# A change to a kernel

A Trainium2 kernel in Tile for eight cores. Each change is traced through the code before it is run; then its result is given, and at the end why.

## The inputs

From the reference program:

~~~python
D_MODEL = 1024
BATCH = 1
SEQ = 1024
DEPTH = 1
D_MIX = D_MODEL
D_PLE = 256
DA = D_MIX // 2
HA = 4
DA_V = DA // HA
DA_QK = DA_V // 2
DB = D_MIX - DA
HB = 16
DB_H = DB // HB
D_IN = 3 * DA + 3 * DB
GRID_W = 64
WIN_R = 8
WIN_C = 16
Q_COLS = 16
K_COLS = 32
ROPE_THETA = 10000.0
EPS = 1e-6
Q_BLOCK = 128
NEG = -1e30
N_GROUPS = 4
EXPERTS_PER_GROUP = 8
N_EXPERTS = N_GROUPS * EXPERTS_PER_GROUP
TOP_K = 2
D_EXPERT = 512
MOE_BLOCK = 128
kernel_name = 'hybrid_diffattn_natten_hmoe_encoder'
_drawn_inputs = setup_float32
def setup_float32(seed: int = 0) -> dict:
    key = jax.random.key(0)
    ks = jax.random.split(key, 25)
    f = jnp.float32
    def nrm(k, shape, scale):
        return jax.random.normal(k, shape, f) * scale
    return {
        'x': nrm(ks[0], (BATCH, SEQ, D_MODEL), 1.0),
        'p': nrm(ks[1], (DEPTH, BATCH, SEQ, D_PLE), 1.0),
        'g_mix': 1.0 + nrm(ks[2], (DEPTH, D_MODEL), 0.02),
        'w_in': nrm(ks[3], (DEPTH, D_MODEL, D_IN), D_MODEL ** -0.5),
        'g_qa': 1.0 + nrm(ks[4], (DEPTH, DA_QK), 0.02),
        'g_ka': 1.0 + nrm(ks[5], (DEPTH, DA_QK), 0.02),
        'lam_q1': nrm(ks[6], (DEPTH, DA_QK), 0.1),
        'lam_k1': nrm(ks[7], (DEPTH, DA_QK), 0.1),
        'lam_q2': nrm(ks[8], (DEPTH, DA_QK), 0.1),
        'lam_k2': nrm(ks[9], (DEPTH, DA_QK), 0.1),
        'g_sub': 1.0 + nrm(ks[10], (DEPTH, DA_V), 0.02),
        'g_qb': 1.0 + nrm(ks[11], (DEPTH, DB_H), 0.02),
        'g_kb': 1.0 + nrm(ks[12], (DEPTH, DB_H), 0.02),
        'rpb': nrm(ks[13], (DEPTH, HB, 2 * WIN_R - 1, 2 * WIN_C - 1), 0.1),
        'w_out': nrm(ks[14], (DEPTH, D_MIX, D_MODEL), D_MIX ** -0.5),
        'g_ffn': 1.0 + nrm(ks[15], (DEPTH, D_MODEL), 0.02),
        'w_rg': nrm(ks[16], (DEPTH, D_MODEL, N_GROUPS), D_MODEL ** -0.5),
        'w_re': nrm(ks[17], (DEPTH, D_MODEL, N_EXPERTS), D_MODEL ** -0.5),
        'w1': nrm(ks[18], (DEPTH, N_EXPERTS, D_MODEL, D_EXPERT), D_MODEL ** -0.5),
        'w3': nrm(ks[19], (DEPTH, N_EXPERTS, D_MODEL, D_EXPERT), D_MODEL ** -0.5),
        'w2': nrm(ks[20], (DEPTH, N_EXPERTS, D_EXPERT, D_MODEL), D_EXPERT ** -0.5),
        'g_plg': 1.0 + nrm(ks[21], (DEPTH, D_MODEL), 0.02),
        'w_plg': nrm(ks[22], (DEPTH, D_MODEL, D_MODEL), D_MODEL ** -0.5),
        'w_ple': nrm(ks[23], (DEPTH, D_PLE, D_MODEL), D_PLE ** -0.5),
        'g_ple': 1.0 + nrm(ks[24], (DEPTH, D_MODEL), 0.02),
    }
def setup_float32(seed=0):
    import zlib
    import numpy as np
    out = dict(_drawn_inputs(seed))
    spreads = {}
    factors = {'g_qa': 2.833,
     'g_ka': 2.73,
     'lam_q1': 2.759,
     'lam_k2': 6.179,
     'g_sub': 3.119,
     'g_qb': 8.0,
     'g_kb': 8.0,
     'rpb': 3.666,
     'g_ffn': 2.73,
     'g_plg': 26.718,
     'g_ple': 25.192}
    for name, (base, spread) in spreads.items():
        noise = np.random.default_rng([zlib.crc32(name.encode()), seed]).standard_normal(out[name].shape)
        drawn = base * np.exp(spread * noise) if base else spread * noise
        out[name] = __import__('jax').numpy.asarray(drawn.astype(out[name].dtype))
    for name, factor in factors.items():
        out[name] = (out[name] * factor).astype(out[name].dtype)
    return out
def setup_inputs():
    return {k: jnp.asarray(v).astype(jnp.bfloat16) for k, v in setup_float32(0).items()}
~~~

## The kernel

This version passes the check below. Parts that the changes do not touch are left out, as marked.

~~~python
import numpy as np
import concourse.bass as bass
import concourse.tile as tile
from concourse import mybir
F32, F16, BF16 = mybir.dt.float32, mybir.dt.float16, mybir.dt.bfloat16
U32, I32 = mybir.dt.uint32, mybir.dt.int32
ACT = mybir.ActivationFunctionType
ALU = mybir.AluOpType
AX = mybir.AxisListType
GROUP = [list(range(8))]
EPS = 1e-6
NEG = -1e30
LAM_INIT = 0.2
# ... lines 14 to 20 left out
def consts():
# ... lines 22 to 24 left out
    rope = np.concatenate([cos, cos, -sin, sin], axis=1).astype(np.float32)
    rope = rope.reshape(8, 128, 128).transpose(1, 0, 2).copy()
# ... lines 27 to 33 left out
    e[31] = np.where(valid, 0.0, NEG)
    import ml_dtypes
    e2 = np.concatenate([e, e], axis=0).reshape(64, 4096).astype(ml_dtypes.bfloat16)
    ident = np.eye(128, dtype=np.float32)
# ... lines 38 to 43 stand in the diff
    rope_d = nc.inline_tensor(rope_np, name="c_rope")
    e2_d = nc.inline_tensor(e2_np, name="c_e2")
    id32_d = nc.inline_tensor(ident_np, name="c_id32")
    id16_d = nc.inline_tensor(ident_np.astype(np.float16), name="c_id16")
    idb_d = nc.inline_tensor(ident_np.astype(ml_dtypes.bfloat16), name="c_idb")
    tri_d = nc.inline_tensor(np.concatenate([tri_np, np.ones((128, 128))], 1).astype(np.float16), name="c_tri")
    out = outs[0]
    import contextlib
    with tc.sbuf_pool(name="keep", bufs=1) as keep, contextlib.ExitStack() as stack, \
            tc.psum_pool(name="psA", bufs=3) as psA, tc.psum_pool(name="psB", bufs=2) as psB:
        def bankA(dt=F32):
            return psA.tile([128, 1024 if dt == F32 else 2048], dt, name="A")
# ... lines 56 to 72 stand in the diff
        wr = keep.tile([128, 8, 36], F32, name="wr")
        gl8 = keep.tile([128, 8], F32, name="gl8")
        iota32 = keep.tile([128, 32], F32, name="iota32")
        iota128 = keep.tile([128, 128], F16, name="iota128")
        tokid = keep.tile([128, 8], F32, name="tokid")
        trash = keep.tile([128, 1], F32, name="trash")
        tri = keep.tile([128, 256], F16, name="tri")
# ... lines 80 to 143 stand in the diff
            T2 = att.tile([65, 2, 1024], F16, name="T2")
            TN = att.tile([97, 4, 1024], F16, name="TN")
# ... lines 146 to 151 stand in the diff
                wraw = pr.tile([128, 8, 448], BF16, name="wraw")
                whi = pr.tile([128, 8, 448], F16, name="whi")
                wlo = pr.tile([128, 8, 384], F16, name="wlo")
                xT = pr.tile([128, 8, 1024], BF16, name="xT")
                nc.scalar.dma_start(out=gm[:], in_=ins["g_mix"][0, :].rearrange("(k p) -> p k", p=128),
                                    allow_slow_non_contiguous=True)
# ... lines 158 to 171 stand in the diff
                rope = pr.tile([128, 8, 128], F32, name="rope")
# ... lines 173 to 206 stand in the diff
                ones = pr.tile([128, 1], BF16, name="ones")
                nc.vector.memset(ones[:], 1.0)
                nc.vector.memset(VD[:, :, 128:130], 1.0)
                nc.vector.memset(VN[:, :, :, 32:34], 1.0)
                nc.vector.memset(T2[64:65, 1, :], 1.0)
                nc.vector.memset(TN[96:97, 2:4, :], 1.0)
                rpT = pr.tile([64, 30], BF16, name="rpT")
                ps = bankB(BF16)
                nc.tensor.transpose(ps[0:64, 0:30], rp[:].rearrange("p a b -> p (a b)"), idb[0:30, 0:30])
                nc.vector.tensor_copy(out=rpT[:], in_=ps[0:64, 0:30])
# ... lines 217 to 236 left out
                for k in range(8):
                    nc.scalar.activation(out=whi[:, k, :], in_=wraw[:, k, :], func=ACT.Copy, scale=gm32[:, k:k + 1])
                    nc.vector.scalar_tensor_tensor(out=wlo[:, k, :], in0=wraw[:, k, 0:384], scalar=gm32[:, k:k + 1],
                                                   in1=whi[:, k, 0:384], op0=ALU.mult, op1=ALU.subtract)
# ... lines 241 to 248 stand in the diff
                        for k in range(8):
                            lt = xT[:, k, ti * 128:ti * 128 + 128]
                            nc.tensor.matmul(ppv[:, t, 0:448], lhsT=lt, rhs=whi[:, k, :], start=k == 0, stop=False)
                            nc.tensor.matmul(ppv[:, t, 0:384], lhsT=lt, rhs=wlo[:, k, :], start=False, stop=k == 7)
                        for k in range(8):
                            nc.tensor.matmul(ppv[:, t, 448:449], lhsT=xs[:, k, t * 128:t * 128 + 128], rhs=ones[:],
                                             start=k == 0, stop=k == 7)
                    sm = prw.tile([128, 64], F32, name="sm")
                    rsx, l0, rx2 = sm[:, 0:2], sm[:, 2:4], sm[:, 4:6]
                    rx2c = sm[:, 8:20].rearrange("p (t s) -> p t s", t=2)
                    ms = sm[:, 20:32].rearrange("p (t s) -> p t s", t=2)
# ... lines 260 to 267 left out
                    nc.vector.tensor_reduce(out=ms[:, :, 0:2], in_=sq[:, :, 0:128].rearrange("p t (g d) -> p t g d", d=64),
                                            axis=AX.X, op=ALU.add)
                    nc.vector.tensor_reduce(out=ms[:, :, 2:6], in_=sq[:, :, 128:256].rearrange("p t (g d) -> p t g d", d=32),
                                            axis=AX.X, op=ALU.add)
# ... lines 272 to 307 left out
                    nc.scalar.copy(out=kn[:, :, :, 1, :], in_=nn[:, :, 2:4, :])
                    nc.gpsimd.tensor_tensor(out=qn[:, :, :, 1, :], in0=nn[:, :, 0:2, :], in1=qn[:, :, :, 0, :], op=ALU.subtract)
                    nc.gpsimd.tensor_tensor(out=kn[:, :, :, 2, :], in0=nn[:, :, 2:4, :], in1=kn[:, :, :, 0, :], op=ALU.subtract)
                    tp = bankA(F16)
                    tpv = tp[:].rearrange("p (s t c) -> p s t c", s=8, t=2)
                    for t in range(2):
                        for s, (a, w) in enumerate([(0, 128), (128, 128), (0, 64), (256, 64), (320, 96), (416, 96), (512, 96), (608, 96)]):
                            nc.tensor.transpose(tpv[0:w, s, t, :], st[:, t, a:a + w], id16[:])
                    cs = slice(b * 256, b * 256 + 256)
                    tq = tp[:].rearrange("p (s c) -> p s c", s=8)
# ... lines 318 to 364 stand in the diff
                    return (kt - i) + (9 if 2 <= i <= 5 else 3)
                pairs = []
                for kt in range(8):
                    il = [i for i in range(8) if lo[i] <= kt <= hi[i]]
                    pairs.append((il[0], il[-1]))
                off = [0]
                for a, z in pairs:
                    off.append(off[-1] + (z - a + 1) * 128)
                PN = smp.tile([128, 2, off[-1]], F16, name="PN")
                for h in range(2):
                    for i in range(8):
                        S = bankA()
# ... lines 377 to 383 left out
                        nc.vector.tensor_tensor_reduce(
                            out=tr[:, 0:n], in0=S[:, 0:n],
                            in1=TQ[:, h, b0:b0 + hi[i] - lo[i] + 1].rearrange("p b a k -> p (b a k)"),
                            scale=1.0, scalar=-3.0e38, op0=ALU.add, op1=ALU.max, accum_out=mf[:, h, i:i + 1])
                    nc.vector.tensor_scalar(out=mneg[:, 1 + h, :], in0=mf[:, h, :], scalar1=-1.0, scalar2=None, op0=ALU.mult)
                    for hf in range(2):
                        mb = bankB()
# ... lines 391 to 394 left out
                    for kt in range(8):
                        a, z = pairs[kt]
                        n = (z - a + 1) * 128
                        S = bankA()
                        for c in range(0, n, 512):
# ... lines 400 to 402 left out
                            for i in range(a + c // 128, a + e // 128):
                                nc.tensor.matmul(S[:, (i - a) * 128:(i - a + 1) * 128],
                                                 lhsT=TQ[:, h, tq_block(i, kt)].rearrange("p a k -> p (a k)"),
                                                 rhs=idb[:], start=False, stop=i == a + e // 128 - 1)
                        nc.scalar.activation(out=PN[:, h, off[kt]:off[kt] + n], in_=S[:, 0:n], func=ACT.Exp)
                for i in range(8):
                    O = bankB()
                    Ov = O[:, 0:68].rearrange("p (h d) -> p h d", h=2)
                    for h in range(2):
                        for kt in range(lo[i], hi[i] + 1):
                            c = off[kt] + (i - pairs[kt][0]) * 128
                            nc.tensor.matmul(Ov[:, h, 0:33], lhsT=PN[:, h, c:c + 128], rhs=VN[:, kt, h, 0:33],
# ... lines 415 to 431 stand in the diff
        osq = own1.tile([128, 4, 128], F32, name="osq")
        nc.scalar.activation(out=osq[:], in_=oA[:], func=ACT.Square)
        st1 = own.tile([128, 32], F32, name="st1")
        nc.vector.tensor_reduce(out=st1[:, 0:4], in_=osq[:], axis=AX.X, op=ALU.add)
        nc.scalar.activation(out=st1[:, 4:8], in_=st1[:, 0:4], func=ACT.Ln, scale=1.0 / 128, bias=epsc[:])
        nc.scalar.activation(out=st1[:, 8:12], in_=st1[:, 4:8], func=ACT.Exp, scale=-0.5)
        nc.vector.tensor_tensor(out=oA[:], in0=oA[:], in1=st1[:, 8:12].unsqueeze(2).to_broadcast([128, 4, 128]), op=ALU.mult)
# ... lines 439 to 448 stand in the diff
        tpv = tp[:].rearrange("p (l k c) -> p l k c", l=2, k=8)
        for l in range(2):
            for k in range(8):
                nc.tensor.transpose(tpv[:, l, k, :], ohl[:, l, k * 128:k * 128 + 128], id16[:])
            (nc.vector.tensor_copy if l else nc.scalar.copy)(out=oT[:, l], in_=tpv[:, l])
        hp = bankA()
        for l in range(2):
            for k in range(8):
                for hf in range(2):
                    nc.tensor.matmul(hp[:, hf * 512:hf * 512 + 512], lhsT=oT[:, l, k, :], rhs=wout[:, k, hf * 512:hf * 512 + 512],
                                     start=l == 0 and k == 0, stop=l == 1 and k == 7)
        h = own.tile([128, 1024], F32, name="h")
        nc.vector.tensor_tensor(out=h[:], in0=hp[:], in1=xown[:], op=ALU.add)
        scr = own.tile([128, 1024], F32, name="scr")
# ... lines 463 to 473 stand in the diff
        nc.vector.tensor_copy(out=xfT[:, 0:4], in_=tp[:, 0:512].rearrange("p (k c) -> p k c", k=4))
        nc.scalar.copy(out=xfT[:, 4:8], in_=tp[:, 512:1024].rearrange("p (k c) -> p k c", k=4))
        lp = bankB()
        for k in range(8):
            nc.tensor.matmul(lp[:, 0:36], lhsT=xfT[:, k, :], rhs=wr[:, k, :], start=k == 0, stop=k == 7)
        lg = own.tile([128, 32], F32, name="lg")
        nc.vector.tensor_copy(out=gl8[:, 0:4], in_=lp[:, 0:4])
        g8 = own.tile([128, 8], F32, name="g8")
        gi = own.tile([128, 8], U32, name="gi")
        nc.vector.max(out=g8[:], in_=gl8[:])
# ... lines 484 to 501 left out
        nc.vector.reciprocal(out=gif[:, 9:10], in_=gif[:, 8:9])
        nc.vector.tensor_tensor(out=gif[:, 10:11], in0=gif[:, 7:8], in1=gif[:, 9:10], op=ALU.mult)
        G1 = own.tile([128, 32], F32, name="G1")
        G2 = own.tile([128, 32], F32, name="G2")
        nc.vector.tensor_scalar(out=G1[:], in0=iota32[:], scalar1=gif[:, 4:5], scalar2=gif[:, 9:10], op0=ALU.is_equal, op1=ALU.mult)
        nc.vector.tensor_scalar(out=G2[:], in0=iota32[:], scalar1=gif[:, 5:6], scalar2=gif[:, 10:11], op0=ALU.is_equal, op1=ALU.mult)
        nc.vector.tensor_tensor(out=G1[:], in0=G1[:], in1=G2[:], op=ALU.add)
        gp = bankB()
        nc.tensor.transpose(gp[0:32, 0:128], G1[:], id32[:])
        GT = own.tile([32, 128], F32, name="GT")
        nc.vector.tensor_copy(out=GT[:], in_=gp[0:32, 0:128])
        GR = own.tile([4, 8, 128], F32, name="GR")
# ... lines 514 to 519 stand in the diff
            nc.tensor.transpose(gp[:, t * 4:t * 4 + 4], GR[:, t, :], id32[0:4, 0:4])
        nc.vector.tensor_copy(out=Gs[:].rearrange("p t e -> p (t e)"), in_=gp[:, 0:32])
        M = own.tile([128, 8, 4], F16, name="M")
        nc.vector.tensor_scalar(out=M[:], in0=Gs[:], scalar1=0.0, scalar2=None, op0=ALU.is_gt)
        cp = bankB()
        cpv = cp[:, 0:32].rearrange("p (t e) -> p t e", e=4)
        nc.tensor.matmul(cpv, lhsT=tri[:, 0:128], rhs=M[:], start=True, stop=False)
        for t in range(7):
            nc.tensor.matmul(cpv[:, t + 1:8], lhsT=tri[:, 128:256], rhs=M[:, t, :].unsqueeze(1).to_broadcast([128, 7 - t, 4]),
# ... lines 529 to 544 left out
        with tc.sbuf_pool(name="ex", bufs=1, side="right") as ex, tc.sbuf_pool(name="exw", bufs=2, side="right") as exw:
# ... lines 546 to 550 left out
            def expert_round():
# ... lines 552 to 563 left out
                for e in range(4):
# ... lines 565 to 584 left out
                    for f in range(4):
                        for hf in range(2):
                            nc.tensor.matmul(yp[:, hf * 512:hf * 512 + 512], lhsT=hT[:, f, :], rhs=W2[e][:, f, hf * 512:hf * 512 + 512],
                                             start=f == 0, stop=f == 3)
                    ys = exw.tile([128, 1024], BF16, name="ys")
                    nc.vector.tensor_scalar(out=ys[:], in0=yp[:], scalar1=info[:, e, 1:2], scalar2=None, op0=ALU.mult)
                    nc.gpsimd.indirect_dma_start(out=acc[:, :], out_offset=bass.IndirectOffsetOnAxis(ap=ids[:, e:e + 1], axis=0),
                                                 in_=ys[:], in_offset=None, compute_op=ALU.add)
            expert_round()
            cnt = nc.values_load(cmaxi[0:1, 0:1], min_val=0, max_val=1024) if hasattr(nc, "values_load") else None
            with tc.If(cnt > 128):
# ... lines 596 to 614 stand in the diff
            for hf in range(2):
                nc.tensor.matmul(zp[:, hf * 512:hf * 512 + 512], lhsT=hnT[:, k, :], rhs=wplg[:, k, hf * 512:hf * 512 + 512],
                                 start=k == 0, stop=k == 7)
        nc.scalar.activation(out=scr[:], in_=zp[:], func=ACT.Tanh, scale=0.5)
        nc.vector.scalar_tensor_tensor(out=scr[:], in0=scr[:], scalar=1.0, in1=pleh[:], op0=ALU.add, op1=ALU.mult)
        ob = own.tile([128, 1024], BF16, name="ob")
        nc.vector.tensor_tensor(out=ob[:], in0=scr[:], in1=h2[:], op=ALU.add)
        oall = nc.dram_tensor("oall", [1024, 1024], BF16)
        mesh.tile_mesh_einops_device(tc, oall[:, :], ob[:], repeat="R p f -> S (R p) f", replica_groups=GROUP)
        nc.sync.dma_start(out=out[0, :, :], in_=oall[:, :])
~~~

## The check

Each version is built for the chip and then run in the instruction-level simulator with its race detector on. The run must end, and the outputs must be finite and agree with the reference within bounds. A version can fail by a data race, a semaphore race, a deadlock, NaN or inf, wrong values, a read of memory that it has not written, or a refusal by the build. The simulator fills memory that was never written with NaN and refuses most reads of bytes that still belong to an earlier tile. Tile gives a tile its slot at its first write; tiles of one tag take their slots in the order in which the code first writes them, while other ready work may be reordered; a deadlock over slots is found when the kernel is built. The race detector takes semaphore waits and drains, with what follows from them, as order. Queue order serves between TensorE's matmuls and transposes, except in the row-tile case below; on another engine it does not order a compute instruction's write after an earlier compute instruction's read, whatever the distance. It also counts as data races, when nothing orders them, two engines on one PSUM bank and 32-partition quadrant, reads included; two matmuls from different row tiles of one tiling mode into one bank and quadrant; and two Pool instructions in which different Q7 cores both read or both write the same 16 partitions, the cores being counted from each operand's start partition. A wait on an engine's compute instruction covers its earlier compute instructions. Most reads of SBUF or PSUM bytes last written under another tensor's name are refused, padding included.

## Change 1, to the kernel above

~~~diff
--- before.py
+++ after.py
@@ -38,6 +38,7 @@
     tri = np.triu(np.ones((128, 128), np.float32))
     return rope, e2, ident, tri
 def kernel(tc, ins, outs):
+    from concourse.kernels.custom_comms import mesh
     nc = tc.nc
     rope_np, e2_np, ident_np, tri_np = consts()
     import ml_dtypes
@@ -56,17 +57,23 @@
         def bankB(dt=F32):
             return psB.tile([128, 512 if dt == F32 else 1024], dt, name="B")
         pid = nc.partition_id()
-        send = keep.tile([128, 8, 192], F32, name="send")
+        midc = tc.sbuf_pool(name="mid", bufs=1, side="right")
+        mid = midc.__enter__()
+        sendD = mid.tile([128, 8, 128], F32, name="sendD")
+        sendN = mid.tile([128, 8, 64], F32, name="sendN")
+        recvD = mid.tile([128, 8, 128], F32, name="recvD")
+        recvN = mid.tile([128, 8, 64], F32, name="recvN")
         id16 = keep.tile([128, 128], F16, name="id16")
         idb = keep.tile([128, 128], BF16, name="idb")
         id32 = keep.tile([128, 128], F32, name="id32")
         epsc = keep.tile([128, 1], F32, name="epsc")
         nc.vector.memset(epsc[:], EPS)
-        wout = keep.tile([128, 8, 1024], BF16, name="wout")
+        nc.scalar.preload_act_table_set("natural_log_exp_and_others")
+        wout = mid.tile([128, 8, 1024], BF16, name="wout")
         W1 = [keep.tile([128, 8, 512], BF16, name=f"W1_{e}") for e in range(4)]
-        W3 = [keep.tile([128, 8, 512], BF16, name=f"W3_{e}") for e in range(3)]
+        W3 = [keep.tile([128, 8, 512], BF16, name=f"W3_{e}") for e in range(2)]
         pleh = keep.tile([128, 1024], F32, name="pleh")
-        xown = keep.tile([128, 1024], BF16, name="xown")
+        xown = mid.tile([128, 1024], BF16, name="xown")
         gffn = keep.tile([128, 1024], BF16, name="gffn")
         gplg = keep.tile([128, 1024], BF16, name="gplg")
         gsub = keep.tile([128, 128], F32, name="gsub")
@@ -80,64 +87,65 @@
         lamt = keep.tile([128, 8], F32, name="lamt")
         xf_all = nc.dram_tensor("xf_all", [1024, 1024], F16)
         acc = nc.dram_tensor("acc", [1152, 1024], BF16)
-        def late_loads():
-            with tc.sbuf_pool(name="ld", bufs=1, side="right") as ld:
-                nc.sync.dma_start(out=wout[:], in_=ins["w_out"][0].rearrange("(k p) c -> p k c", p=128))
-                nc.sync.dma_start(out=xown[:], in_=ins["x"][0, bass.ds(pid * 128, 128), :])
-                zt = ld.tile([128, 1024], BF16, name="zt")
-                nc.gpsimd.memset(zt[:], 0.0)
-                for r in range(9):
-                    nc.gpsimd.dma_start(out=acc[r * 128:r * 128 + 128, :], in_=zt[:])
-                nc.gpsimd.dma_start(out=tri[:], in_=tri_d[:, :])
-                nc.gpsimd.dma_start(out=gffn[:], in_=ins["g_ffn"][0:1, :].partition_broadcast(128))
-                nc.gpsimd.dma_start(out=gplg[:], in_=ins["g_plg"][0:1, :].partition_broadcast(128))
-                gple = ld.tile([128, 1024], BF16, name="gple")
-                nc.gpsimd.dma_start(out=gple[:], in_=ins["g_ple"][0:1, :].partition_broadcast(128))
-                gs = ld.tile([128, 128], BF16, name="gs")
-                nc.gpsimd.dma_start(out=gs[:], in_=ins["g_sub"][0:1, :].partition_broadcast(128))
-                nc.gpsimd.tensor_scalar(out=gsub[:], in0=gs[:], scalar1=1.0 - LAM_INIT, scalar2=None, op0=ALU.mult)
-                wrb = ld.tile([128, 8, 36], BF16, name="wrb")
-                nc.gpsimd.dma_start(out=wrb[:, :, 0:4], in_=ins["w_rg"][0].rearrange("(k p) c -> p k c", p=128))
-                nc.gpsimd.dma_start(out=wrb[:, :, 4:36], in_=ins["w_re"][0].rearrange("(k p) c -> p k c", p=128))
-                nc.gpsimd.tensor_copy(out=wr[:], in_=wrb[:])
-                lv = ld.tile([128, 4, 64], BF16, name="lv")
-                for j, nm in enumerate(["lam_q1", "lam_k1", "lam_q2", "lam_k2"]):
-                    nc.gpsimd.dma_start(out=lv[:, j, :], in_=ins[nm][0:1, :].partition_broadcast(128))
-                lpr = ld.tile([128, 2, 64], F32, name="lpr")
-                for j in range(2):
-                    nc.gpsimd.tensor_tensor(out=lpr[:, j, :], in0=lv[:, 2 * j, :], in1=lv[:, 2 * j + 1, :], op=ALU.mult)
-                nc.vector.tensor_reduce(out=lamt[:, 0:2], in_=lpr[:], axis=AX.X, op=ALU.add)
-                nc.scalar.activation(out=lamt[:, 2:4], in_=lamt[:, 0:2], func=ACT.Exp)
-                nc.vector.tensor_tensor(out=lamt[:, 4:5], in0=lamt[:, 3:4], in1=lamt[:, 2:3], op=ALU.subtract)
-                nc.vector.tensor_scalar(out=lamt[:, 5:6], in0=lamt[:, 4:5], scalar1=-LAM_INIT, scalar2=None, op0=ALU.add)
-                nc.vector.memset(gl8[:], -1.0e30)
-                nc.gpsimd.iota(iota32[:], pattern=[[1, 32]], base=0, channel_multiplier=0, allow_small_or_imprecise_dtypes=True)
-                nc.gpsimd.iota(iota128[:], pattern=[[1, 128]], base=0, channel_multiplier=0, allow_small_or_imprecise_dtypes=True)
-                nc.gpsimd.iota(tokid[:], pattern=[[128, 8]], base=0, channel_multiplier=1, allow_small_or_imprecise_dtypes=True)
-                nc.gpsimd.iota(trash[:], pattern=[[0, 1]], base=1024, channel_multiplier=1, allow_small_or_imprecise_dtypes=True)
-                pown = ld.tile([128, 256], BF16, name="pown")
-                nc.sync.dma_start(out=pown[:], in_=ins["p"][0, 0, bass.ds(pid * 128, 128), :])
-                wple = ld.tile([128, 2, 1024], BF16, name="wple")
-                nc.sync.dma_start(out=wple[:], in_=ins["w_ple"][0].rearrange("(k p) c -> p k c", p=128))
-                pT = ld.tile([128, 2, 128], BF16, name="pT")
-                ps = bankB(BF16)
-                for k in range(2):
-                    nc.tensor.transpose(ps[:, k * 128:k * 128 + 128], pown[:, k * 128:k * 128 + 128], idb[:])
-                nc.vector.tensor_copy(out=pT[:].rearrange("p k c -> p (k c)"), in_=ps[:, 0:256])
-                pp = bankA()
-                for k in range(2):
-                    for hf in range(2):
-                        nc.tensor.matmul(pp[:, hf * 512:hf * 512 + 512], lhsT=pT[:, k, :], rhs=wple[:, k, hf * 512:hf * 512 + 512],
-                                         start=k == 0, stop=k == 1)
-                nc.scalar.activation(out=pleh[:], in_=pp[:], func=ACT.Square, accum_out=lamt[:, 6:7])
-                nc.scalar.activation(out=lamt[:, 6:7], in_=lamt[:, 6:7], func=ACT.Ln, scale=1.0 / 1024, bias=epsc[:])
-                nc.scalar.activation(out=lamt[:, 7:8], in_=lamt[:, 6:7], func=ACT.Exp, scale=-0.5)
-                nc.vector.tensor_scalar(out=lamt[:, 7:8], in0=lamt[:, 7:8], scalar1=0.5, scalar2=None, op0=ALU.mult)
-                nc.vector.scalar_tensor_tensor(out=pleh[:], in0=pp[:], scalar=lamt[:, 7:8], in1=gple[:], op0=ALU.mult, op1=ALU.mult)
-                for e in range(4):
-                    nc.sync.dma_start(out=W1[e][:], in_=ins["w1"][0, e].rearrange("(k p) f -> p k f", p=128))
-                for e in range(3):
-                    nc.sync.dma_start(out=W3[e][:], in_=ins["w3"][0, e].rearrange("(k p) f -> p k f", p=128))
+        zt = mid.tile([128, 1024], BF16, name="zt")
+        gple = mid.tile([128, 1024], BF16, name="gple")
+        pown = mid.tile([128, 256], BF16, name="pown")
+        wple = mid.tile([128, 2, 1024], BF16, name="wple")
+        def small_loads():
+            nc.gpsimd.memset(zt[:], 0.0)
+            nc.gpsimd.dma_start(out=tri[:], in_=tri_d[:, :])
+            gs = mid.tile([128, 128], BF16, name="gs")
+            nc.gpsimd.dma_start(out=gs[:], in_=ins["g_sub"][0:1, :].partition_broadcast(128))
+            nc.gpsimd.tensor_scalar(out=gsub[:], in0=gs[:], scalar1=1.0 - LAM_INIT, scalar2=None, op0=ALU.mult)
+            wrb = mid.tile([128, 8, 36], BF16, name="wrb")
+            nc.gpsimd.dma_start(out=wrb[:, :, 0:4], in_=ins["w_rg"][0].rearrange("(k p) c -> p k c", p=128))
+            nc.gpsimd.dma_start(out=wrb[:, :, 4:36], in_=ins["w_re"][0].rearrange("(k p) c -> p k c", p=128))
+            nc.gpsimd.tensor_copy(out=wr[:], in_=wrb[:])
+            lv = mid.tile([128, 4, 64], BF16, name="lv")
+            for j, nm in enumerate(["lam_q1", "lam_k1", "lam_q2", "lam_k2"]):
+                nc.gpsimd.dma_start(out=lv[:, j, :], in_=ins[nm][0:1, :].partition_broadcast(128))
+            nc.gpsimd.dma_start(out=gffn[:], in_=ins["g_ffn"][0:1, :].partition_broadcast(128))
+            nc.gpsimd.dma_start(out=gplg[:], in_=ins["g_plg"][0:1, :].partition_broadcast(128))
+            nc.gpsimd.dma_start(out=gple[:], in_=ins["g_ple"][0:1, :].partition_broadcast(128))
+            nc.gpsimd.iota(iota32[:], pattern=[[1, 32]], base=0, channel_multiplier=0, allow_small_or_imprecise_dtypes=True)
+            nc.gpsimd.iota(iota128[:], pattern=[[1, 128]], base=0, channel_multiplier=0, allow_small_or_imprecise_dtypes=True)
+            nc.gpsimd.iota(tokid[:], pattern=[[128, 8]], base=0, channel_multiplier=1, allow_small_or_imprecise_dtypes=True)
+            nc.gpsimd.iota(trash[:], pattern=[[0, 1]], base=1024, channel_multiplier=1, allow_small_or_imprecise_dtypes=True)
+            lpr = mid.tile([128, 2, 64], F32, name="lpr")
+            for j in range(2):
+                nc.gpsimd.tensor_tensor(out=lpr[:, j, :], in0=lv[:, 2 * j, :], in1=lv[:, 2 * j + 1, :], op=ALU.mult)
+            nc.vector.memset(gl8[:], -1.0e30)
+            nc.sync.dma_start(out=xown[:], in_=ins["x"][0, bass.ds(pid * 128, 128), :])
+            nc.sync.dma_start(out=pown[:], in_=ins["p"][0, 0, bass.ds(pid * 128, 128), :])
+            nc.sync.dma_start(out=wple[:], in_=ins["w_ple"][0].rearrange("(k p) c -> p k c", p=128))
+            nc.sync.dma_start(out=wout[:], in_=ins["w_out"][0].rearrange("(k p) c -> p k c", p=128))
+            for e in range(4):
+                nc.sync.dma_start(out=W1[e][:], in_=ins["w1"][0, e].rearrange("(k p) f -> p k f", p=128))
+            for e in range(2):
+                nc.sync.dma_start(out=W3[e][:], in_=ins["w3"][0, e].rearrange("(k p) f -> p k f", p=128))
+            for r in range(9):
+                nc.sync.dma_start(out=acc[r * 128:r * 128 + 128, :], in_=zt[:])
+            return lpr
+        def embedding(lpr):
+            nc.vector.tensor_reduce(out=lamt[:, 0:2], in_=lpr[:], axis=AX.X, op=ALU.add)
+            nc.scalar.activation(out=lamt[:, 2:4], in_=lamt[:, 0:2], func=ACT.Exp)
+            nc.vector.tensor_tensor(out=lamt[:, 4:5], in0=lamt[:, 3:4], in1=lamt[:, 2:3], op=ALU.subtract)
+            nc.vector.tensor_scalar(out=lamt[:, 5:6], in0=lamt[:, 4:5], scalar1=-LAM_INIT, scalar2=None, op0=ALU.add)
+            pT = mid.tile([128, 2, 128], BF16, name="pT")
+            ps = bankB(BF16)
+            for k in range(2):
+                nc.tensor.transpose(ps[:, k * 128:k * 128 + 128], pown[:, k * 128:k * 128 + 128], idb[:])
+            nc.vector.tensor_copy(out=pT[:].rearrange("p k c -> p (k c)"), in_=ps[:, 0:256])
+            pp = bankA()
+            for k in range(2):
+                for hf in range(2):
+                    nc.tensor.matmul(pp[:, hf * 512:hf * 512 + 512], lhsT=pT[:, k, :], rhs=wple[:, k, hf * 512:hf * 512 + 512],
+                                     start=k == 0, stop=k == 1)
+            nc.scalar.activation(out=pleh[:], in_=pp[:], func=ACT.Square, accum_out=lamt[:, 6:7])
+            nc.scalar.activation(out=lamt[:, 6:7], in_=lamt[:, 6:7], func=ACT.Ln, scale=1.0 / 1024, bias=epsc[:])
+            nc.scalar.activation(out=lamt[:, 7:8], in_=lamt[:, 6:7], func=ACT.Exp, scale=-0.5)
+            nc.vector.tensor_scalar(out=lamt[:, 7:8], in0=lamt[:, 7:8], scalar1=0.5, scalar2=None, op0=ALU.mult)
+            nc.vector.scalar_tensor_tensor(out=pleh[:], in0=pp[:], scalar=lamt[:, 7:8], in1=gple[:], op0=ALU.mult, op1=ALU.mult)
         nlam = lamt[:, 5:6]
         with tc.sbuf_pool(name="att", bufs=1, side="right") as att:
             T1 = att.tile([128, 2, 1024], F16, name="T1")
@@ -146,6 +154,8 @@
             VD = att.tile([128, 8, 258], F16, name="VD")
             VN = att.tile([128, 8, 2, 34], F16, name="VN")
             TQ = att.tile([128, 2, 12, 2, 64], BF16, name="TQ")
+            mneg = att.tile([128, 3, 8], F16, name="mneg")
+            mf = att.tile([128, 2, 8], F32, name="mf")
             with tc.sbuf_pool(name="pr", bufs=1, side="right") as pr, tc.sbuf_pool(name="prw", bufs=2, side="right") as prw:
                 gm = pr.tile([128, 8], BF16, name="gm")
                 gm32 = pr.tile([128, 8], F32, name="gm32")
@@ -158,14 +168,16 @@
                 w_in = ins["w_in"][0, :, :].rearrange("(k p) c -> p k c", p=128)
                 offs = [(pid * 64, 64), (pid * 64 + 512, 64), (pid * 64 + 1536, 64), (pid * 64 + 2048, 64),
                         ((pid // 2) * 128 + 1024, 128), (pid * 64 + 2560, 64)]
-                c0 = 0
                 engs = [nc.sync, nc.scalar]
-                for n, (o, w) in enumerate(offs):
-                    engs[n % 2].dma_start(out=wraw[:, :, c0:c0 + w], in_=w_in[:, :, bass.ds(o, w)])
-                    c0 += w
-                for t in range(8):
-                    nc.sync.dma_start_transpose(out=xT[:, :, t * 128:(t + 1) * 128],
-                                                in_=ins["x"][0, t * 128:(t + 1) * 128, :])
+                for kh in range(2):
+                    c0 = 0
+                    for n, (o, w) in enumerate(offs):
+                        engs[n % 2].dma_start(out=wraw[:, kh * 4:kh * 4 + 4, c0:c0 + w],
+                                              in_=w_in[:, kh * 4:kh * 4 + 4, bass.ds(o, w)])
+                        c0 += w
+                    for t in range(kh, 8 if kh else 1):
+                        nc.sync.dma_start_transpose(out=xT[:, :, t * 128:(t + 1) * 128],
+                                                    in_=ins["x"][0, t * 128:(t + 1) * 128, :])
                 nc.gpsimd.dma_start(out=id16[:], in_=id16_d[:, :])
                 nc.gpsimd.dma_start(out=idb[:], in_=idb_d[:, :])
                 nc.gpsimd.dma_start(out=id32[:], in_=id32_d[:, :])
@@ -173,34 +185,34 @@
                 nc.scalar.dma_start(out=rope[:], in_=rope_d[:, :, :])
                 e2 = pr.tile([64, 64, 64], BF16, name="e2")
                 nc.scalar.dma_start(out=e2[:].rearrange("p a b -> p (a b)"), in_=e2_d[:, :])
-                gains = pr.tile([128, 4, 64], BF16, name="gains")
+                gains = pr.tile([128, 2, 64], BF16, name="gains")
                 for j, nm in enumerate(["g_qa", "g_ka"]):
                     nc.gpsimd.dma_start(out=gains[:, j, :], in_=ins[nm][0:1, :].partition_broadcast(128))
-                    for hf in range(2):
-                        nc.gpsimd.dma_start(out=gains[:, 2 + j, hf * 32:hf * 32 + 32],
-                                            in_=ins[nm][0:1, (1 - hf) * 32:(2 - hf) * 32].partition_broadcast(128))
-                gnb = pr.tile([128, 4, 32], BF16, name="gnb")
+                gnb = pr.tile([128, 2, 32], BF16, name="gnb")
                 for j, nm in enumerate(["g_qb", "g_kb"]):
-                    for hf in range(2):
-                        nc.gpsimd.dma_start(out=gnb[:, 2 * j + hf, :], in_=ins[nm][0:1, :].partition_broadcast(128))
+                    nc.gpsimd.dma_start(out=gnb[:, j, :], in_=ins[nm][0:1, :].partition_broadcast(128))
                 rp = pr.tile([30, 2, 32], BF16, name="rp")
                 nc.gpsimd.memset(rp[:], 1.0)
                 rps = ins["rpb"][0, bass.ds(pid * 2, 2), :, :].rearrange("h r c -> (h r) c")
                 for j in range(2):
-                    nc.gpsimd.dma_start(out=rp[:, j, 0:31], in_=rps)
+                    nc.scalar.dma_start(out=rp[:, j, 0:31], in_=rps)
+                lpr = small_loads()
                 gn = pr.tile([128, 4, 32], F32, name="gn")
-                nc.vector.tensor_scalar(out=gn[:, 0:2, :], in0=gnb[:, 0:2, :], scalar1=32 ** -0.5, scalar2=None, op0=ALU.mult)
-                nc.vector.tensor_copy(out=gn[:, 2:4, :], in_=gnb[:, 2:4, :])
-                g32 = pr.tile([128, 4, 64], F32, name="g32")
-                for j, s in enumerate([0.125, 1.0, 0.125, 1.0]):
-                    nc.vector.tensor_scalar(out=g32[:, j, :], in0=gains[:, j, :], scalar1=s, scalar2=None, op0=ALU.mult)
+                for j in range(2):
+                    nc.gpsimd.tensor_scalar(out=gn[:, j, :], in0=gnb[:, 0, :], scalar1=32 ** -0.5, scalar2=None, op0=ALU.mult)
+                    nc.gpsimd.tensor_copy(out=gn[:, 2 + j, :], in_=gnb[:, 1, :])
+                g32 = pr.tile([128, 2, 64], F32, name="g32")
+                for j, s in enumerate([0.125, 1.0]):
+                    nc.gpsimd.tensor_scalar(out=g32[:, j, :], in0=gains[:, j, :], scalar1=s, scalar2=None, op0=ALU.mult)
                 Ct = pr.tile([128, 8, 2, 64], F32, name="Ct")
                 St = pr.tile([128, 8, 2, 64], F32, name="St")
                 for j in range(2):
                     nc.gpsimd.tensor_tensor(out=Ct[:, :, j, :], in0=rope[:, :, 0:64],
                                             in1=g32[:, j, :].unsqueeze(1).to_broadcast([128, 8, 64]), op=ALU.mult)
-                    nc.gpsimd.tensor_tensor(out=St[:, :, j, :], in0=rope[:, :, 64:128],
-                                            in1=g32[:, 2 + j, :].unsqueeze(1).to_broadcast([128, 8, 64]), op=ALU.mult)
+                    for hf in range(2):
+                        nc.gpsimd.tensor_tensor(
+                            out=St[:, :, j, hf * 32:hf * 32 + 32], in0=rope[:, :, 64 + hf * 32:96 + hf * 32],
+                            in1=g32[:, j, 32 - hf * 32:64 - hf * 32].unsqueeze(1).to_broadcast([128, 8, 32]), op=ALU.mult)
                 cst6 = pr.tile([128, 6], F32, name="cst6")
                 nc.vector.memset(cst6[:, 0:2], 1.0 / 64)
                 nc.vector.memset(cst6[:, 2:6], 1.0 / 32)
@@ -241,8 +253,8 @@
                 for b in range(4):
                     pp = bankA()
                     ppv = pp[:].rearrange("p (t c) -> p t c", t=2)
-                    xs = prw.tile([128, 8, 256], BF16, name="xs")
-                    nc.gpsimd.tensor_tensor(out=xs[:], in0=xT[:, :, b * 256:b * 256 + 256],
+                    xs = pr.tile([128, 8, 256], BF16, name="xs")
+                    nc.vector.tensor_tensor(out=xs[:], in0=xT[:, :, b * 256:b * 256 + 256],
                                             in1=xT[:, :, b * 256:b * 256 + 256], op=ALU.mult)
                     for t in range(2):
                         ti = b * 2 + t
@@ -318,47 +330,15 @@
                     nc.vector.tensor_copy(out=T1[:, :, cs], in_=tq[:, 0:2, :])
                     nc.scalar.copy(out=T2[0:64, :, cs], in_=tq[0:64, 2:4, :])
                     nc.scalar.copy(out=TN[0:96, :, cs], in_=tq[0:96, 4:8, :])
-            late_loads()
-            late1 = stack.enter_context(tc.sbuf_pool(name="late1", bufs=1))
-            W3.append(late1.tile([128, 8, 512], BF16, name="W3_3"))
-            nc.sync.dma_start(out=W3[3][:], in_=ins["w3"][0, 3].rearrange("(k p) f -> p k f", p=128))
-            W2 = [late1.tile([128, 4, 1024], BF16, name=f"W2_{e}") for e in range(4)]
-            for e in range(4):
+            late1 = stack.enter_context(tc.sbuf_pool(name="late1", bufs=1, reuse_waits="tile"))
+            for e in range(2, 4):
+                W3.append(late1.tile([128, 8, 512], BF16, name=f"W3_{e}"))
+                nc.sync.dma_start(out=W3[e][:], in_=ins["w3"][0, e].rearrange("(k p) f -> p k f", p=128))
+            W2 = [late1.tile([128, 4, 1024], BF16, name=f"W2_{e}") for e in range(3)]
+            for e in range(3):
                 nc.sync.dma_start(out=W2[e][:], in_=ins["w2"][0, e].rearrange("(k p) f -> p k f", p=128))
-            with tc.sbuf_pool(name="sm", bufs=1, side="right") as smp, tc.sbuf_pool(name="smw", bufs=2, side="right") as smw:
-                mneg = smp.tile([128, 3, 8], F16, name="mneg")
-                mf = smp.tile([128, 2, 8], F32, name="mf")
+            with tc.sbuf_pool(name="sm", bufs=1, side="right", reuse_waits="tile") as smp, tc.sbuf_pool(name="smw", bufs=2, side="right", reuse_waits="tile") as smw:
                 PT = smp.tile([128, 8, 1024], F16, name="PT")
-                for i in range(8):
-                    S = bankA()
-                    for hf in range(2):
-                        nc.tensor.matmul(S[:, hf * 512:hf * 512 + 512], lhsT=T1[:, 0, i * 128:i * 128 + 128],
-                                         rhs=T1[:, 1, hf * 512:hf * 512 + 512], start=True, stop=True)
-                    nc.vector.tensor_reduce(out=mneg[:, 0, i:i + 1], in_=S[:], axis=AX.X, op=ALU.max, negate=True)
-                for hf in range(2):
-                    mb = bankB()
-                    for i in range(4):
-                        nc.tensor.matmul(mb[64:65, i * 128:i * 128 + 128], lhsT=mneg[:, 0, hf * 4 + i:hf * 4 + i + 1],
-                                         rhs=id16[:], start=True, stop=True)
-                    nc.vector.tensor_copy(out=T2[64:65, 0, hf * 512:hf * 512 + 512], in_=mb[64:65, :])
-                for kt in range(8):
-                    S = bankA()
-                    for hf in range(2):
-                        o = S[:, hf * 512:hf * 512 + 512]
-                        nc.tensor.matmul(o, lhsT=T1[:, 1, kt * 128:kt * 128 + 128], rhs=T1[:, 0, hf * 512:hf * 512 + 512],
-                                         start=True, stop=False)
-                        nc.tensor.matmul(o, lhsT=T2[:, 1, kt * 128:kt * 128 + 128], rhs=T2[:, 0, hf * 512:hf * 512 + 512],
-                                         start=False, stop=True)
-                    nc.scalar.activation(out=PT[:, kt, :], in_=S[:], func=ACT.Exp)
-                for i in range(8):
-                    O = bankB()
-                    for kt in range(8):
-                        lt = PT[:, kt, i * 128:i * 128 + 128]
-                        nc.tensor.matmul(O[:, 0:129], lhsT=lt, rhs=VD[:, kt, 0:129], start=kt == 0, stop=False)
-                        nc.tensor.matmul(O[:, 0:128], lhsT=lt, rhs=VD[:, kt, 130:258], start=False, stop=kt == 7)
-                    rc = smw.tile([128, 1], F32, name="rc")
-                    nc.vector.reciprocal(out=rc[:], in_=O[:, 128:129])
-                    nc.scalar.activation(out=send[:, i, 0:128], in_=O[:, 0:128], func=ACT.Copy, scale=rc[:])
                 lo = [0, 0, 0, 1, 2, 3, 4, 4]
                 hi = [3, 3, 4, 5, 6, 7, 7, 7]
                 def tq_block(i, kt):
@@ -415,17 +395,49 @@
                                              start=kt == lo[i], stop=kt == hi[i])
                     rc = smw.tile([128, 2], F32, name="rcn")
                     nc.vector.reciprocal(out=rc[:], in_=Ov[:, :, 32])
-                    nc.vector.tensor_tensor(out=send[:, i, 128:192].rearrange("p (h d) -> p h d", h=2), in0=Ov[:, :, 0:32],
+                    nc.vector.tensor_tensor(out=sendN[:, i, :].rearrange("p (h d) -> p h d", h=2), in0=Ov[:, :, 0:32],
                                             in1=rc[:].unsqueeze(2).to_broadcast([128, 2, 32]), op=ALU.mult)
-        from concourse.kernels.custom_comms import mesh
+                mesh.tile_mesh_alltoall_device(tc, recvN[:], sendN[:], "R P S F -> S P R F", replica_groups=GROUP)
+                for i in range(8):
+                    S = bankA()
+                    for hf in range(2):
+                        nc.tensor.matmul(S[:, hf * 512:hf * 512 + 512], lhsT=T1[:, 0, i * 128:i * 128 + 128],
+                                         rhs=T1[:, 1, hf * 512:hf * 512 + 512], start=True, stop=True)
+                    nc.vector.tensor_reduce(out=mneg[:, 0, i:i + 1], in_=S[:], axis=AX.X, op=ALU.max, negate=True)
+                for hf in range(2):
+                    mb = bankB()
+                    for i in range(4):
+                        nc.tensor.matmul(mb[64:65, i * 128:i * 128 + 128], lhsT=mneg[:, 0, hf * 4 + i:hf * 4 + i + 1],
+                                         rhs=id16[:], start=True, stop=True)
+                    nc.vector.tensor_copy(out=T2[64:65, 0, hf * 512:hf * 512 + 512], in_=mb[64:65, :])
+                for kt in range(8):
+                    S = bankA()
+                    for hf in range(2):
+                        o = S[:, hf * 512:hf * 512 + 512]
+                        nc.tensor.matmul(o, lhsT=T1[:, 1, kt * 128:kt * 128 + 128], rhs=T1[:, 0, hf * 512:hf * 512 + 512],
+                                         start=True, stop=False)
+                        nc.tensor.matmul(o, lhsT=T2[:, 1, kt * 128:kt * 128 + 128], rhs=T2[:, 0, hf * 512:hf * 512 + 512],
+                                         start=False, stop=True)
+                    nc.scalar.activation(out=PT[:, kt, :], in_=S[:], func=ACT.Exp)
+                for i in range(8):
+                    O = bankB()
+                    for kt in range(8):
+                        lt = PT[:, kt, i * 128:i * 128 + 128]
+                        nc.tensor.matmul(O[:, 0:129], lhsT=lt, rhs=VD[:, kt, 0:129], start=kt == 0, stop=False)
+                        nc.tensor.matmul(O[:, 0:128], lhsT=lt, rhs=VD[:, kt, 130:258], start=False, stop=kt == 7)
+                    rc = smw.tile([128, 1], F32, name="rc")
+                    nc.vector.reciprocal(out=rc[:], in_=O[:, 128:129])
+                    nc.scalar.activation(out=sendD[:, i, :], in_=O[:, 0:128], func=ACT.Copy, scale=rc[:])
+                embedding(lpr)
         own = stack.enter_context(tc.sbuf_pool(name="own", bufs=1))
         ctx2 = tc.sbuf_pool(name="own1", bufs=1, side="right")
         own1 = ctx2.__enter__()
+        W2.append(own.tile([128, 4, 1024], BF16, name="W2_3"))
+        nc.sync.dma_start(out=W2[3][:], in_=ins["w2"][0, 3].rearrange("(k p) f -> p k f", p=128))
         wplg = own.tile([128, 8, 1024], BF16, name="wplg")
         nc.sync.dma_start(out=wplg[:], in_=ins["w_plg"][0].rearrange("(k p) c -> p k c", p=128))
-        recv = own1.tile([128, 8, 192], F32, name="recv")
-        mesh.tile_mesh_alltoall_device(tc, recv[:], send[:], "R P S F -> S P R F", replica_groups=GROUP)
-        rv = recv[:].rearrange("p (h m) f -> p h m f", m=2)
+        mesh.tile_mesh_alltoall_device(tc, recvD[:], sendD[:], "R P S F -> S P R F", replica_groups=GROUP)
+        rv = recvD[:].rearrange("p (h m) f -> p h m f", m=2)
         oA = own1.tile([128, 4, 128], F32, name="oA")
         nc.vector.scalar_tensor_tensor(out=oA[:], in0=rv[:, :, 1, 0:128], scalar=nlam, in1=rv[:, :, 0, 0:128],
                                        op0=ALU.mult, op1=ALU.add)
@@ -439,10 +451,10 @@
         nc.vector.tensor_tensor(out=oA[:], in0=oA[:], in1=gsub[:].unsqueeze(1).to_broadcast([128, 4, 128]), op=ALU.mult)
         ohl = own1.tile([128, 2, 1024], F16, name="ohl")
         nc.scalar.copy(out=ohl[:, 0, 0:512].rearrange("p (h d) -> p h d", h=4), in_=oA[:])
-        nc.scalar.copy(out=ohl[:, 0, 512:1024].rearrange("p (h d) -> p h d", h=8), in_=recv[:, :, 128:192])
+        nc.scalar.copy(out=ohl[:, 0, 512:1024].rearrange("p (h d) -> p h d", h=8), in_=recvN[:])
         nc.vector.tensor_tensor(out=ohl[:, 1, 0:512].rearrange("p (h d) -> p h d", h=4), in0=oA[:],
                                 in1=ohl[:, 0, 0:512].rearrange("p (h d) -> p h d", h=4), op=ALU.subtract)
-        nc.vector.tensor_tensor(out=ohl[:, 1, 512:1024].rearrange("p (h d) -> p h d", h=8), in0=recv[:, :, 128:192],
+        nc.vector.tensor_tensor(out=ohl[:, 1, 512:1024].rearrange("p (h d) -> p h d", h=8), in0=recvN[:],
                                 in1=ohl[:, 0, 512:1024].rearrange("p (h d) -> p h d", h=8), op=ALU.subtract)
         oT = own1.tile([128, 2, 8, 128], F16, name="oT")
         tp = bankA(F16)
@@ -463,11 +475,11 @@
         nc.scalar.activation(out=scr[:], in_=h[:], func=ACT.Square, accum_out=st1[:, 12:13])
         nc.scalar.activation(out=st1[:, 13:14], in_=st1[:, 12:13], func=ACT.Ln, scale=1.0 / 1024, bias=epsc[:])
         nc.scalar.activation(out=st1[:, 14:15], in_=st1[:, 13:14], func=ACT.Exp, scale=-0.5)
-        xf = own.tile([128, 1024], F32, name="xf")
+        xf = own.tile([128, 1024], F32, name="xf", tag="xf")
         nc.vector.scalar_tensor_tensor(out=xf[:], in0=h[:], scalar=st1[:, 14:15], in1=gffn[:], op0=ALU.mult, op1=ALU.mult)
-        xf16 = own.tile([128, 1024], F16, name="xf16")
+        xf16 = own.tile([128, 1024], F16, name="xf16", tag="xf16")
         nc.scalar.copy(out=xf16[:], in_=xf[:])
-        xfT = own.tile([128, 8, 128], F32, name="xfT")
+        xfT = own.tile([128, 8, 128], F32, name="xfT", tag="xfT")
         tp = bankA()
         for k in range(8):
             nc.tensor.transpose(tp[:, k * 128:k * 128 + 128], xf[:, k * 128:k * 128 + 128], id32[:])
@@ -514,6 +526,7 @@
         mesh.tile_mesh_einops_device(tc, GR[:], GT[:], rearrange="R (S e) t -> S e R t", replica_groups=GROUP)
         mesh.tile_mesh_einops_device(tc, xf_all[:, :], xf16[:], repeat="R p f -> S (R p) f", replica_groups=GROUP)
         ctx2.__exit__(None, None, None)
+        midc.__exit__(None, None, None)
         Gs = own.tile([128, 8, 4], F32, name="Gs")
         gp = bankB()
         for t in range(8):
@@ -596,19 +609,19 @@
                 with tc.For_i(0, 7, 1):
                     nc.vector.tensor_scalar(out=slot16[:], in0=slot16[:], scalar1=-128.0, scalar2=None, op0=ALU.add)
                     expert_round()
-        moe = own.tile([128, 1024], BF16, name="moe")
+        moe = own.tile([128, 1024], BF16, name="moe", tag="xf16")
         mesh.tile_mesh_reducescatter_device(tc, moe[:], acc[0:1024, :], "R (S p) f -> S p f", replica_groups=GROUP)
         h2 = h
         nc.vector.tensor_tensor(out=h2[:], in0=h[:], in1=moe[:], op=ALU.add)
         nc.scalar.activation(out=scr[:], in_=h2[:], func=ACT.Square, accum_out=st1[:, 16:17])
         nc.scalar.activation(out=st1[:, 17:18], in_=st1[:, 16:17], func=ACT.Ln, scale=1.0 / 1024, bias=epsc[:])
         nc.scalar.activation(out=st1[:, 18:19], in_=st1[:, 17:18], func=ACT.Exp, scale=-0.5)
-        hn = own.tile([128, 1024], F16, name="hn")
+        hn = own.tile([128, 1024], F16, name="hn", tag="xf")
         nc.vector.scalar_tensor_tensor(out=hn[:], in0=h2[:], scalar=st1[:, 18:19], in1=gplg[:], op0=ALU.mult, op1=ALU.mult)
         tp = bankA(F16)
         for k in range(8):
             nc.tensor.transpose(tp[:, k * 128:k * 128 + 128], hn[:, k * 128:k * 128 + 128], id16[:])
-        hnT = own.tile([128, 8, 128], F16, name="hnT")
+        hnT = own.tile([128, 8, 128], F16, name="hnT", tag="xfT")
         nc.vector.tensor_copy(out=hnT[:].rearrange("p k c -> p (k c)"), in_=tp[:, 0:1024])
         zp = bankA()
         for k in range(8):
~~~

### Trace

1. Hunks in order.
 - The `mesh` import moves to the top of `kernel`.
 - `send` is split into `sendD`/`sendN`, with `recvD`/`recvN`, in a new right-side pool `mid`. `wout` and `xown` move there, `W3` in `keep` shrinks to two tiles, and an activation table preload is added.
 - `late_loads` becomes `small_loads` (called inside `pr`) and `embedding` (called at the end of `sm`). The `acc` zero fills move to the sync queue.
 - `mneg`, `mf` move to `att`.
 - The `wraw` loads are split in two halves of k, with the x transposes between them.
 - `gains`, `gnb`, `g32` shrink; `gn`, `g32`, `St` are built on GpSimd; `rp` is loaded from the scalar queue.
 - `xs` moves to `pr` with one buffer and to VectorE.
 - `late1` holds W3_2, W3_3 and three W2 tiles; `reuse_waits="tile"` appears on three pools.
 - The neighbourhood attention now runs before the dense one, with its own all-to-all.
 - `W2_3` goes to `own`; readers use `recvD`/`recvN`.
 - Tags `xf`, `xf16`, `xfT` are shared with `hn`, `moe`, `hnT`; `mid` closes after `ctx2`.

2. Split loads. Does every byte of `wraw` and `xT` get written? For kh=0, k 0:4 receives six pieces of widths 64, 64, 64, 64, 128, 64, so c0 ends at 448. For kh=1, k 4:8 receives the same. Transposes: `range(kh, 8 if kh else 1)` gives t=0, then t=1..7. All eight blocks are written, all from the sync queue, so there is one transposing stream. Covered.

3. Gains. The old St factor for half hf was the gain slice `(1 - hf) * 32`, scaled 0.125 or 1.0. The new one reads `g32[:, j, 32 - hf * 32:64 - hf * 32]`: hf=0 gives 32:64, hf=1 gives 0:32. Rope columns are 64:96 and 96:128. The values match. `gn[:, j]` for j=0,1 is q scaled by 32**-0.5 and `gn[:, 2 + j]` is k; the old layout held q twice, then k twice. Same values. All these GpSimd operands are in SBUF and start at partition 0, so each core stays on its own 16 partitions.

4. `rp`. The GpSimd memset of 1.0 covers [30,2,32], then the two scalar-queue DMAs fill columns 0:31. They overlap the memset through one tile, so Tile supplies the wait. GpSimd needs nothing from the scalar queue before that memset, so there is no cycle.

5. `xs` with one buffer. Trip b=0: VectorE writes it and 16 one-column matmuls read it. Trip b=1: the write waits for those matmuls. They need only `ones` and `xs`, plus the `pp` bank, for which psA has three slots. Trip b=3 waits on b=2 alike. Nothing closes a loop. The squares are bf16 on either engine.

6. `acc`. Could zero fills on sync land after the indirect accumulates on GpSimd? The DMA page of the Trainium skill says queues do not order DMAs, so the order must come from a semaphore. Both name `acc`, and Tile tracks write-after-write per tensor; `oall`, written by a mesh call and read by `nc.sync.dma_start(out=out[0, :, :], in_=oall[:, :])`, rests on the same tracking. `zt` is memset on GpSimd first and read by nine sync DMAs. All nine blocks, 1152 rows, are zeroed.

7. Moved names. `lpr` is written by GpSimd in `small_loads` and read in `embedding`. `pown`, `wple`, `gple` are loaded in `small_loads` and read in `embedding`. `lamt[:, 5:6]`, read as `nlam`, is written in `embedding`, which precedes the `oA` instruction. `pleh` is read near the end. `idb` is loaded in `pr`. `epsc` is memset at the start. Every read has an earlier write under its own name.

8. Reordered attention. The neighbourhood part writes `mneg[:, 1 + h, :]` and reads its own rows; the dense part writes `mneg[:, 0, i:i+1]` for i=0..7 and then transposes it. `T2[64:65, 0]` is written in two halves before the K=65 matmuls; `T2[64:65, 1]` was memset in `pr`. `PT` for kt=0..7 is written before `O` for i=0 reads all eight. `lo`, `hi` now stand before their uses. The 128-row and 65-row matmuls accumulate in the same bank as one group with start on the first. Both have operands starting at partition 0, so neither lies in a separate row tile.

9. PSUM. Tags A (three slots of two banks) and B (two of one) total eight banks, as before. `embedding` takes one B, then one A; each is evacuated by instructions that need no further slot. `pp` is read last by `scalar_tensor_tensor`, which needs `lamt[:, 7:8]`, computed from its own Square. No slot wait can cycle.

10. Communication. `sendN` is written for i=0..7 as `p (h d)` with h=2, d=32, width 64, then sent; `sendD` at width 128. `rv` views `recvD` as h=4, m=2, and `recvN` is copied to eight blocks of 64. These are the old columns 0:128 and 128:192. Could the early exchange meet a peer still transposing? The hang page of the Trainium skill warns of transposes beside remote writes; Tile serializes transposes against collectives and remote sends on a core. Across cores, each peer's exchange needs all of its own projections first. How the mesh call announces readiness is not printed.

11. Lifetimes. On the right side `mid` opens before `att`, `pr`, `sm` and `own1`; `ctx2.__exit__` precedes `midc.__exit__`, so closing is nested. The last reads of `wout` and `xown` (output projection and `h`) come before. Tiles created in `mid` while `pr` is open resemble `gm = pr.tile` after `prw` is open: `pr` must grow under an already opened pool on the same side, in the code that passes.

12. Space, bytes per partition.
 - `keep`: W1 32768, W3 16384, `pleh` 4096, `gffn` and `gplg` 4096, identities 1024, the rest 2720, in all about 61088.
 - `mid`: exchange buffers 12288, `wout` 16384, `xown`, `zt`, `gple` 6144, `pown` 512, `wple` 4096, `gs` 256, `wrb` 576, `lv`, `lpr`, `pT` 1536: 41792.
 - `att`: 4096+4096+8192+4128+1088+6144+128 = 27872.
 - `late1`: 5 × 8192 = 40960.
 - `sm`: `PT` 16384; `PN` has 3+4+5+6+6+5+4+3 = 36 blocks of 128, so 18432.

 The sum is 206528 against about 212992. That leaves 6464 for `smw`: the two reciprocal tags take about 128, and `tr`, on an unprinted line, spans at most 640 columns; two fp32 buffers would be 5120. The total is then 211776, which fits by 1216.

13. The `pr` phase: 61088 + 41792 + 27872 + printed `pr` tiles of about 63168 make 193920. This leaves 19072 for `prw` and unprinted tiles. The old printed figure is 189760, so growth is 4160. Lines 260 to 267 and 272 to 307 are left out, so this total cannot be formed. It stays the largest uncertainty.

14. Shared tags in `own`. `moe` (2048) takes the `xf16` slot after the gather has read it; `hn` (2048 of 4096) takes the `xf` slot after its transposes; `hnT` takes `xfT` after the router matmuls. Each new tile is written whole before its read, and no older tile is read after. `W2` indices 0..2 are in `late1`, and 3 is appended before the experts; `W3` gets 2 and 3 in order.

15. Waits on reuse. `late1` loads on sync wait for `pr` tiles to be released; nothing behind them on sync is needed by `pr`. `W2_3` and `wplg` wait for the attention pools, whose work needs no later sync DMA. The exact effect of `reuse_waits="tile"` is not printed; its name keeps a wait per reused tile.

16. Weighing: no certain fault is found. The riskiest new access is the zero fill of `acc` on another queue, closed by Tile's tracking of the tensor. Tight space would be the next candidate, as a build refusal. The forecast is a pass.

Verdict before the run: it passes the check (chance of passing: 77 in 100).

### Result

The version passed the check.

## Why change 1 passed

A near version was refused by the build:

~~~text
ValueError: Not enough space for pool "sm" with 34 kb per partition, max_allocated=0 in MemoryType.SB. There was 32.15625 kb per partition left
Pool allocated at kernel.py:364
~~~

From that version to this one (the hunks that bear on the fault; 6 others are left out):

~~~diff
--- before.py
+++ after.py
@@ -58,8 +58,10 @@
             return psB.tile([128, 512 if dt == F32 else 1024], dt, name="B")
         pid = nc.partition_id()
-        sendD = keep.tile([128, 8, 128], F32, name="sendD")
-        sendN = keep.tile([128, 8, 64], F32, name="sendN")
-        recvD = keep.tile([128, 8, 128], F32, name="recvD")
-        recvN = keep.tile([128, 8, 64], F32, name="recvN")
+        midc = tc.sbuf_pool(name="mid", bufs=1, side="right")
+        mid = midc.__enter__()
+        sendD = mid.tile([128, 8, 128], F32, name="sendD")
+        sendN = mid.tile([128, 8, 64], F32, name="sendN")
+        recvD = mid.tile([128, 8, 128], F32, name="recvD")
+        recvN = mid.tile([128, 8, 64], F32, name="recvN")
         id16 = keep.tile([128, 128], F16, name="id16")
         idb = keep.tile([128, 128], BF16, name="idb")
@@ -68,9 +70,9 @@
         nc.vector.memset(epsc[:], EPS)
         nc.scalar.preload_act_table_set("natural_log_exp_and_others")
-        wout = keep.tile([128, 8, 1024], BF16, name="wout")
+        wout = mid.tile([128, 8, 1024], BF16, name="wout")
         W1 = [keep.tile([128, 8, 512], BF16, name=f"W1_{e}") for e in range(4)]
         W3 = [keep.tile([128, 8, 512], BF16, name=f"W3_{e}") for e in range(2)]
         pleh = keep.tile([128, 1024], F32, name="pleh")
-        xown = keep.tile([128, 1024], BF16, name="xown")
+        xown = mid.tile([128, 1024], BF16, name="xown")
         gffn = keep.tile([128, 1024], BF16, name="gffn")
         gplg = keep.tile([128, 1024], BF16, name="gplg")
@@ -333,6 +335,6 @@
                 W3.append(late1.tile([128, 8, 512], BF16, name=f"W3_{e}"))
                 nc.sync.dma_start(out=W3[e][:], in_=ins["w3"][0, e].rearrange("(k p) f -> p k f", p=128))
-            W2 = [late1.tile([128, 4, 1024], BF16, name=f"W2_{e}") for e in range(4)]
-            for e in range(4):
+            W2 = [late1.tile([128, 4, 1024], BF16, name=f"W2_{e}") for e in range(3)]
+            for e in range(3):
                 nc.sync.dma_start(out=W2[e][:], in_=ins["w2"][0, e].rearrange("(k p) f -> p k f", p=128))
             with tc.sbuf_pool(name="sm", bufs=1, side="right", reuse_waits="tile") as smp, tc.sbuf_pool(name="smw", bufs=2, side="right", reuse_waits="tile") as smw:
@@ -431,4 +433,6 @@
         ctx2 = tc.sbuf_pool(name="own1", bufs=1, side="right")
         own1 = ctx2.__enter__()
+        W2.append(own.tile([128, 4, 1024], BF16, name="W2_3"))
+        nc.sync.dma_start(out=W2[3][:], in_=ins["w2"][0, 3].rearrange("(k p) f -> p k f", p=128))
         wplg = own.tile([128, 8, 1024], BF16, name="wplg")
         nc.sync.dma_start(out=wplg[:], in_=ins["w_plg"][0].rearrange("(k p) c -> p k c", p=128))
@@ -523,4 +527,5 @@
         mesh.tile_mesh_einops_device(tc, xf_all[:, :], xf16[:], repeat="R p f -> S (R p) f", replica_groups=GROUP)
         ctx2.__exit__(None, None, None)
+        midc.__exit__(None, None, None)
         Gs = own.tile([128, 8, 4], F32, name="Gs")
         gp = bankB()
~~~

The place where the near version broke is the space for pool `sm`, and it holds here because `late1` carries three `W2` tiles.

`sm` needs 16384 bytes for `PT` and 2 × 36 × 128 × 2 = 18432 for `PN`: 34816 bytes, the 34 kb of the message. In the near version `late1` held W3_2, W3_3 and four `W2` tiles, 49152 bytes, and 32.15625 kb (32928 bytes) was left: 1888 too few.

`W2 = [late1.tile([128, 4, 1024], BF16, name=f"W2_{e}") for e in range(3)]` removes one 8192-byte tile, so 41120 remain and `sm` leaves 6304 for `smw`. The build's acceptance shows that `smw` fits there. The fourth tile comes from `own`, opened after `sm` and `smw` have closed.

Moving tiles from `keep` to `mid` frees nothing at this point, since `mid` is still open; `midc.__exit__(None, None, None)` returns that space before the expert pools open. No run shows the `range(3)` edit with those tiles left in `keep`.

The rule is the message's: a pool's whole size must fit in what the open pools leave. The SBUF page gives about 208 KiB usable. The kernel before change 1 also had 40960 bytes in `late1`.

On a chip. No chip run of this version is shown, and a pass in the simulator leaves that open.

The trace in hindsight. The forecast was right. Step 12 decided it: recounted, `keep` 61088, `mid` 41792, `att` 27872, `late1` 40960 and `sm` 34816 give 206528.

The figures there that rest on 212992 are off: "That leaves 6464 for `smw`" and "which fits by 1216". If the left-out hunks change no size at this point, the message implies 32928 + 179904 = 212832 usable bytes on the same counting, so 6304 is left for `smw`, and with the assumed `smw` of 5248 the margin is 1056. The 19072 of step 13 shrinks by the same 160. That `smw` size is itself a guess, as `tr` stands on a left-out line.

Step 1 puts the x transposes between the two halves of the `wraw` loads; only t=0 stands there, and t=1..7 follow the second half, as step 2 has it. Step 13 left the `pr` phase open; the pass settles that it fits. Step 10 left the mesh call's readiness open, and step 15 took `reuse_waits="tile"` from its name; the pass shows no fault from either in the simulator. Step 16 ranked `acc` above space, while the near version failed on space.

To carry over. When a change moves tiles between SBUF pools, add up every pool open at the moment each later pool opens: a move between two pools that are both open, with the same `bufs` and no shared tag, saves nothing there, while deferring a tile to a pool opened later does.
